# A change to a kernel

A Trainium2 kernel in Tile for eight cores. Each change is traced through the code before it is run; then its result is given, and at the end why.

## The inputs

From the reference program:

~~~python
D_MODEL = 1024
BATCH = 1
SEQ = 2048
DEPTH = 2
HEAD_DIM = 64
ATTN_WIDTH = D_MODEL
N_Q_HEADS = ATTN_WIDTH // HEAD_DIM
N_KV_HEADS = N_Q_HEADS // 4
Q_PER_KV = N_Q_HEADS // N_KV_HEADS
KV_WIDTH = N_KV_HEADS * HEAD_DIM
WINDOW = 128
ATTN_BLOCK = 128
D_INNER = D_MODEL
SSM_HEAD_DIM = 64
N_SSM_HEADS = D_INNER // SSM_HEAD_DIM
N_SSM_GROUPS = 2
SSM_HEADS_PER_GROUP = N_SSM_HEADS // N_SSM_GROUPS
D_STATE = 128
CONV_WIDTH = 4
CHUNK = 128
CONV_CH = D_INNER + 2 * N_SSM_GROUPS * D_STATE
MIX_WIDTH = ATTN_WIDTH + D_INNER
IN_SPLITS = tuple(int(s) for s in np.cumsum([ATTN_WIDTH, KV_WIDTH, KV_WIDTH, ATTN_WIDTH, D_INNER, CONV_CH]))
IN_WIDTH = IN_SPLITS[-1] + N_SSM_HEADS
DEEPNORM_ALPHA = (2.0 * DEPTH) ** 0.25
DEEPNORM_BETA = (8.0 * DEPTH) ** -0.25
LN_EPS = 1e-5
RMS_EPS = 1e-5
kernel_name = "hybrid_swa_sink_ssd_deepnorm"
_drawn_inputs = setup_float32
def setup_float32(seed: int = 0) -> dict:
    key = jax.random.key(0)
    ks = jax.random.split(key, 12)
    f32 = jnp.float32
    x = jax.random.normal(ks[0], (BATCH, SEQ, D_MODEL), f32)
    w_in = jax.random.normal(ks[1], (DEPTH, D_MODEL, IN_WIDTH), f32) * D_MODEL ** -0.5
    conv_w = jax.random.normal(ks[2], (DEPTH, CONV_WIDTH, CONV_CH), f32) * CONV_WIDTH ** -0.5
    conv_b = jax.random.normal(ks[3], (DEPTH, CONV_CH), f32) * 0.02
    dt0 = jnp.exp(jax.random.uniform(ks[4], (DEPTH, N_SSM_HEADS), f32) * (jnp.log(0.1) - jnp.log(0.001)) + jnp.log(0.001))
    dt_bias = dt0 + jnp.log(-jnp.expm1(-dt0))
    a_log = jnp.log(jax.random.uniform(ks[5], (DEPTH, N_SSM_HEADS), f32, 1.0, 16.0))
    d_skip = 1.0 + 0.1 * jax.random.normal(ks[6], (DEPTH, N_SSM_HEADS), f32)
    ssm_norm_w = 1.0 + 0.02 * jax.random.normal(ks[7], (DEPTH, D_INNER), f32)
    sinks = jax.random.normal(ks[8], (DEPTH, N_Q_HEADS), f32)
    w_out = jax.random.normal(ks[9], (DEPTH, MIX_WIDTH, D_MODEL), f32) * (MIX_WIDTH ** -0.5 * DEEPNORM_BETA)
    ln_g = 1.0 + 0.02 * jax.random.normal(ks[10], (DEPTH, D_MODEL), f32)
    ln_b = 0.02 * jax.random.normal(ks[11], (DEPTH, D_MODEL), f32)
    return {"x": x, "w_in": w_in, "conv_w": conv_w, "conv_b": conv_b, "dt_bias": dt_bias,
            "a_log": a_log, "d_skip": d_skip, "ssm_norm_w": ssm_norm_w, "sinks": sinks,
            "w_out": w_out, "ln_g": ln_g, "ln_b": ln_b}
def setup_float32(seed=0):
    import zlib
    import numpy as np
    out = dict(_drawn_inputs(seed))
    spreads = {}
    factors = {'conv_b': 5.864, 'ssm_norm_w': 8.0, 'sinks': 67.087}
    for name, (base, spread) in spreads.items():
        noise = np.random.default_rng([zlib.crc32(name.encode()), seed]).standard_normal(out[name].shape)
        drawn = base * np.exp(spread * noise) if base else spread * noise
        out[name] = __import__('jax').numpy.asarray(drawn.astype(out[name].dtype))
    for name, factor in factors.items():
        out[name] = (out[name] * factor).astype(out[name].dtype)
    return out
def setup_inputs():
    return {k: jnp.asarray(v).astype(jnp.bfloat16) for k, v in setup_float32(0).items()}
~~~

## The kernel

This version passes the check below. Parts that the changes do not touch are left out, as marked.

~~~python
import numpy as np
import ml_dtypes
import concourse.bass as bass
import concourse.tile as tile
from concourse import mybir
F32 = mybir.dt.float32
BF16 = mybir.dt.bfloat16
U8 = mybir.dt.uint8
ALU = mybir.AluOpType
ACTF = mybir.ActivationFunctionType
AX = mybir.AxisListType
GROUPS = [list(range(8))]
ALPHA = (2.0 * 2) ** 0.25
NBUF = 8
MANUAL = {mybir.EngineType.PE}
def input_shard_spec():
    return {}
def _constants():
    p = np.arange(128)
    bf = ml_dtypes.bfloat16
# ... lines 21 to 30 left out
    core = np.zeros((8, 128, 8), np.float32)
    for k in range(8):
        core[k, :, 0] = 0.0 if k == 0 else 1.0
        core[k, :, 4] = 1.0e30 if k == 0 else 0.0
        for t in range(3):
            if k > 0:
                core[k, 3 * (k - 1) + t, 1 + t] = 1.0
    return {"cbf": cbf, "cf": cf, "core": core}
def kernel(tc, ins, outs):
    nc = tc.nc
    V, S, G, T, SY = nc.vector, nc.scalar, nc.gpsimd, nc.tensor, nc.sync
    cons = {k: nc.inline_tensor(v, name="c_" + k) for k, v in _constants().items()}
    x, w_in, w_out = ins["x"], ins["w_in"], ins["w_out"]
    out = outs[0]
    from contextlib import ExitStack
    with ExitStack() as st:
        cp = st.enter_context(tc.sbuf_pool(name="const", bufs=1))
        wp = st.enter_context(tc.sbuf_pool(name="wts", bufs=NBUF))
        lp = st.enter_context(tc.sbuf_pool(name="layer", bufs=1))
        sp = st.enter_context(tc.sbuf_pool(name="work", bufs=2))
        pmm = st.enter_context(tc.psum_pool(name="pmm", bufs=4))
        psS = st.enter_context(tc.psum_pool(name="psS", bufs=1))
        ptp = st.enter_context(tc.psum_pool(name="ptp", bufs=2))
        pid_s = SY.partition_id()
        pid_g = G.partition_id()
        def mm_tile():
            return pmm.tile([128, 512], F32, name="mm", tag="mm")
        def tp_tile():
            return ptp.tile([128, 1024], BF16, name="tp", tag="tp")
        xtok = [lp.tile([128, 1024], BF16, name=f"xtok{b}", tag=f"xtok{b}") for b in range(2)]
        for b in range(2):
            SY.dma_start(out=xtok[b][:], in_=x[0, bass.ds(pid_s * 256 + 128 * b, 128), :])
        cbf = cp.tile([128, 512], BF16, name="cbf")
        S.dma_start(out=cbf[:], in_=cons["cbf"][:, :])
        cf = cp.tile([128, 512], F32, name="cf")
        S.dma_start(out=cf[:], in_=cons["cf"][:, :])
        dist = cf[:, 0:128]
# ... lines 68 to 76 stand in the diff
            i = wnext[0]
            if i >= len(WCH):
                return
            wnext[0] += 1
            l, c0 = WCH[i]
            if c0 >= 0:
                t = wp.tile([128, 8, 512], BF16, name="w", tag="w")
                src = w_in[l, :, c0:c0 + 512].rearrange("(k p) c -> p k c", p=128)
                n = 8 // parts
                for q in range(parts):
                    SY.dma_start(out=t[:, q * n:(q + 1) * n, :], in_=src[:, q * n:(q + 1) * n, :])
            else:
                r0 = (-1 - c0) * 512
                t = wp.tile([128, 4, 1024], BF16, name="w", tag="w")
                SY.dma_start(out=t[:], in_=w_out[l, r0:r0 + 512, :].rearrange("(c p) m -> p c m", p=128))
            wtile[(l, c0)] = t
        load_next(4)
# ... lines 94 to 109 stand in the diff
            V.tensor_scalar(t[:], t[:], 0.5, None, ALU.mult)
            return t
        brow = load_brow(0)
        for _ in range(NBUF - 2):
            load_next()
# ... lines 115 to 124 stand in the diff
                for k in range(4):
                    G.affine_select(out=d[:, k * 12 + t0:k * 12 + t1, :],
                                    in_=cwb[:, l * 48 + k * 12 + t0:l * 48 + k * 12 + t1].unsqueeze(2)
                                    .to_broadcast([128, t1 - t0, 128]),
# ... lines 129 to 144 stand in the diff
            prev = lp.tile([128, 8, 128], BF16, name="prev", tag="prev")
            outs_ = [kvall, stin, prev]
            if l == 0:
                outs_.append(lp.tile([24, 1024], BF16, name="halo_n", tag="halo1"))
            cm = tc.collective(replica_groups=GROUPS, shared_outs=[t[:] for t in outs_], sems=len(outs_))
            return cm, cm.__enter__(), outs_
        def exchange(cc, i, dst, src, **how):
            inc = cc.remote_dma_broadcast_einops(dst[:], src, remote_sem=cc.sems[i], **how)
            cc.wait_inc(cc.sems[i], inc, acquire=[dst[:]])
        def v_project(l, xT, vsb, b):
            wkv = wtile[(l, 1024)]
            ps = mm_tile()
            for k in range(8):
                T.matmul(ps[:, 0:256], lhsT=xT[:, k, 4 + 128 * b:132 + 128 * b],
                         rhs=wkv[:, k, 256:512], start=k == 0, stop=k == 7)
            S.copy(vsb[:, b, :], ps[:, 0:256])
        def k_project(l, xT, kT, kTs):
            wkv = wtile[(l, 1024)]
            for kp in range(2):
                ps = mm_tile()
                for k in range(8):
                    T.matmul(ps[:, :256], lhsT=wkv[:, k, kp * 128:(kp + 1) * 128], rhs=xT[:, k, 4:260],
                             start=k == 0, stop=k == 7)
                V.tensor_copy(kT[:, kp, :], ps[:, :256])
                S.copy(kTs[64:128, kp, :], ps[0:64, :256])
                S.copy(kTs[0:64, kp, :], ps[64:128, :256])
        def zs_project(l, xT, gzs, b, n):
            wz = wtile[(l, 2560 + 512 * n)]
            ps = mm_tile()
            for k in range(8):
                T.matmul(ps[:], lhsT=xT[:, k, 4 + 128 * b:132 + 128 * b], rhs=wz[:, k, :],
                         start=k == 0, stop=k == 7)
# ... lines 177 to 213 stand in the diff
                t = lp.tile([128, 1024], BF16, name=tag, tag=tag)
                G.dma_start(out=t[:], in_=ins[nm][l].partition_broadcast(128))
                return t
            def bch(ap):
                return ap.unsqueeze(2).to_broadcast([128, 16, 64])
            def bc8(ap):
                return ap.unsqueeze(2).to_broadcast([128, 8, 64])
            def bc2(ap):
                return ap.unsqueeze(1).to_broadcast([128, 2, 16])
            kT = lp.tile([128, 2, 256], BF16, name="kT", tag="kT")
            kTs = lp.tile([128, 2, 256], BF16, name="kTs", tag="kTs")
            vsb = lp.tile([128, 2, 256], BF16, name="vsb", tag="vsb")
            gzs = lp.tile([128, 2, 1024], BF16, name="gzs", tag="gzs")
            if l == 0:
                v_project(l, xT, vsb, 0)
            else:
                v_project(l, xT, vsb, 0)
                zs_project(l, xT, gzs, 0, 0)
                zs_project(l, xT, gzs, 0, 1)
                ln_T_prev(1)
# ... lines 234 to 239 stand in the diff
            hm = lp.tile([128, 768], BF16, name="hm", tag="hm")
            G.tensor_copy(hm[:, 512:768], vsb[:, 1, :])
            G.tensor_copy(hm[:, 0:256].rearrange("p (a t) -> p a t", a=2), kT[:, :, 128:256])
            G.tensor_copy(hm[:, 256:512].rearrange("p (a t) -> p a t", a=2), kTs[:, :, 128:256])
            exchange(cc, 0, kvall, hm[:], repeat="R p f -> S p R f")
            if l == 1:
                diag = build_diag(1)
                brow = load_brow(1)
            wnb, lng, lnb = bcd("ssm_norm_w", "wnb"), bcd("ln_g", "lng"), bcd("ln_b", "lnb")
            diagD = lp.tile([128, 8, 128], BF16, name="diagD", tag="diagD")
            G.affine_select(out=diagD[:], in_=dcol[:, l, :].unsqueeze(2).to_broadcast([128, 8, 128]),
                            compare_op=ALU.is_equal, fill=0.0, base=0, pattern=[[0, 8], [-1, 128]],
                            channel_multiplier=1)
            wdt = wdt2[:, l]
            pd = mm_tile()
            for b in range(2):
                for k in range(8):
                    T.matmul(pd[:, b * 16:b * 16 + 16], lhsT=xT[:, k, 4 + 128 * b:132 + 128 * b], rhs=wdt[:, k, :],
                             start=k == 0, stop=k == 7)
            u = sp.tile([128, 2, 16], F32, name="u", bufs=1)
            V.tensor_tensor(u[:], pd[:, 0:32].rearrange("p (b h) -> p b h", b=2), bc2(bf[:, 0, l, :]), ALU.add)
            e1 = sp.tile([128, 2, 16], F32, name="e1", bufs=1)
            V.scalar_tensor_tensor(e1[:], u[:], -1.0, u[:], ALU.mult, ALU.min)
            S.activation(e1[:], e1[:], ACTF.Exp)
            S.activation(e1[:], e1[:], ACTF.Ln, bias=1.0)
            dt = lp.tile([128, 2, 16], F32, name="dt", tag="dt")
            V.scalar_tensor_tensor(dt[:], u[:], 0.0, e1[:], ALU.max, ALU.add)
            dA = lp.tile([128, 2, 16], F32, name="dA", tag="dA")
            V.tensor_tensor(dA[:], dt[:], bc2(ae[:, l, :]), ALU.mult)
            dAb = lp.tile([128, 2, 16], BF16, name="dAb", tag="dAb")
            V.tensor_copy(dAb[:], dA[:])
            ex = lp.tile([128, 3, 2, 16], F32, name="ex", tag="ex")
            ecs, dte, cdec = ex[:, 0], ex[:, 1], ex[:, 2]
            dd0 = lp.tile([128, 16], F32, name="dd0", tag="dd0")
            def cumsums():
                pc = mm_tile()
                for i in range(3):
                    T.matmul(pc[:, i * 32:(i + 1) * 32], lhsT=cf[:, 128 + i * 128:256 + i * 128],
                             rhs=dA[:].rearrange("p b h -> p (b h)"), start=True, stop=True)
                S.activation(ex[:].rearrange("p a b h -> p (a b h)"), pc[:, 0:96], ACTF.Exp)
                V.tensor_tensor(dd0[:], dte[:, 0, :], cdec[:, 1, :], ALU.mult)
            def halo_cols():
                ph = mm_tile()
                for k in range(8):
                    T.matmul(ph[:, k * 3:(k + 1) * 3], lhsT=halo24[:, k * 128:(k + 1) * 128], rhs=sel[:],
                             start=True, stop=True)
                if l == 0:
                    V.tensor_copy(xT[:, :, 1:4], ph[:, 0:24].rearrange("p (k t) -> p k t", k=8))
                else:
                    fb = sp.tile([128, 8], F32, name="fb", bufs=1)
                    V.tensor_scalar(fb[:], lnc[:, 8:16], flag, None, ALU.mult)
                    for k in range(8):
                        V.tensor_scalar(xT[:, k, 1:4], ph[:, k * 3:(k + 1) * 3], lnc[:, k:k + 1],
                                        fb[:, k:k + 1], ALU.mult, ALU.add)
            xsT = lp.tile([128, 8, 256], BF16, name="xsT", tag="xsT")
            bcT = lp.tile([128, 4, 256], BF16, name="bcT", tag="bcT")
            xrs = {}
            def xproj(c):
                wx = wtile[(l, 3584 + 512 * (c // 4))]
                ps = mm_tile()
                o = (c % 4) * 128
                for k in range(8):
                    T.matmul(ps[:, :259], lhsT=wx[:, k, o:o + 128], rhs=xT[:, k, 1:260],
                             start=k == 0, stop=k == 7)
                xr = sp.tile([128, 260], BF16, name="xr", bufs=3)
                S.copy(xr[:, 0:259], ps[:, :259])
                xrs[c] = xr
                if c % 4 == 3:
                    load_next()
            def xconv(c):
                xr = xrs.pop(c)
                pcv = mm_tile()
                T.matmul(pcv[:, :256], lhsT=brow[:, c * 128:(c + 1) * 128], rhs=ones[:], start=True, stop=False)
                for t in range(4):
                    T.matmul(pcv[:, :256], lhsT=diag[:, t * 12 + c, :], rhs=xr[:, t:t + 256],
                             start=False, stop=t == 3)
                th = sp.tile([128, 256], BF16, name="th", bufs=3)
                S.activation(th[:], pcv[:, :256], ACTF.Tanh)
                dst = xsT[:, c, :] if c < 8 else bcT[:, c - 8, :]
                V.scalar_tensor_tensor(dst, th[:], 1.0, pcv[:, :256], ALU.add, ALU.mult)
            qTs = [lp.tile([128, 4, 256], BF16, name=f"qT{kp}", tag=f"qT{kp}") for kp in range(2)]
            def q_tile(kp, g):
                wq = wtile[(l, 512 * kp)]
                ps = mm_tile()
                for k in range(8):
                    T.matmul(ps[:, :256], lhsT=wq[:, k, g * 128:(g + 1) * 128],
                             rhs=xT[:, k, 4:260], start=k == 0, stop=k == 7)
                S.activation(qTs[kp][:, g, :], ps[:, :256], ACTF.Copy, scale=-0.125)
                if g == 3:
                    load_next()
# ... lines 330 to 333 left out
            def att_a(kp, b, gp):
# ... lines 335 to 364 left out
                for s in range(2):
                    V.copy_predicated(Ss[s][:, :, 0:128], mask_u8, Ss[s][:, :, 128:256])
                    for gi in range(2):
# ... lines 368 to 372 left out
                        S.activation(P[:, i, :], pe[:, i, :], ACTF.Exp, bias=mx[:, j:j + 1], scale=-1.0,
                                     accum_out=sm[:, j:j + 1])
                acc[kp, b, gp] = P
            def att_b(kp, b, gp):
                P = acc.pop((kp, b, gp))
                tp = tp_tile()
                for i in range(4):
                    T.transpose(tp[:, i * 128:(i + 1) * 128], P[:, i, :], ident)
                tv = tp[:, 0:512].rearrange("p (i t) -> p i t", i=4)
                po = sp.tile([128, 4, 128], BF16, name="po")
                pp = sp.tile([128, 4, 128], BF16, name="pp")
                V.tensor_tensor(po[:], tv, le_b.unsqueeze(1).to_broadcast([128, 4, 128]), ALU.mult)
                V.tensor_tensor(pp[:], tv, gt_b.unsqueeze(1).to_broadcast([128, 4, 128]), ALU.mult)
                acc[kp, b, gp, 1] = (po, pp)
            an = {}
            def att_c(kp, b, gp):
                kv = 2 * kp + gp
                po, pp = acc.pop((kp, b, gp, 1))
                if gp == 0:
                    acc[kp, b, "av"] = mm_tile()
                av = acc[kp, b, "av"]
                vprev = (vsb[:, 0, kv * 64:(kv + 1) * 64] if b == 1
                         else kvh[:, 512 + kv * 64:512 + (kv + 1) * 64])
                for s in range(2):
                    for gi in range(2):
                        i, j = 2 * s + gi, 4 * gp + 2 * gi + s
                        o = av[:, j * 64:(j + 1) * 64]
                        T.matmul(o, lhsT=po[:, i, :], rhs=vsb[:, b, kv * 64:(kv + 1) * 64],
                                 start=True, stop=False)
                        T.matmul(o, lhsT=pp[:, i, :], rhs=vprev, start=False, stop=True)
                if gp == 1:
                    mx, sm = acc[kp, b]
                    es = sp.tile([128, 8], F32, name="es")
                    V.tensor_tensor(es[:], bf[:, 3, l, 8 * kp:8 * kp + 8], mx[:], ALU.add)
                    S.activation(es[:], es[:], ACTF.Exp)
# ... lines 408 to 414 stand in the diff
            gzt = {}
            def za_tile(kp, g):
                wz = wtile[(l, 1536 + 512 * kp)]
                if g == 0:
                    gzt[kp] = lp.tile([128, 4, 256], BF16, name=f"gz{kp}", tag=f"gz{kp}")
                ps = mm_tile()
                for k in range(8):
                    T.matmul(ps[:, :256], lhsT=wz[:, k, g * 128:(g + 1) * 128],
                             rhs=xT[:, k, 4:260], start=k == 0, stop=k == 7)
                th = sp.tile([128, 256], BF16, name="th", bufs=3)
                S.activation(th[:], ps[:, :256], ACTF.Tanh, scale=0.5)
                V.scalar_tensor_tensor(gzt[kp][:, g, :], th[:], 1.0, ps[:, :256], ALU.add, ALU.mult)
                if g == 3:
                    load_next()
            def gate(kp, b):
                tp = tp_tile()
                for g in range(4):
                    T.transpose(tp[:, g * 128:(g + 1) * 128],
                                an[kp, b][:, 2 * g:2 * g + 2, :].rearrange("p h d -> p (h d)"), ident)
                V.tensor_tensor(attT[kp][:, :, b * 128:(b + 1) * 128], tp[:, 0:512].rearrange("p (g t) -> p g t", g=4),
                                gzt[kp][:, :, b * 128:(b + 1) * 128], ALU.mult)
            xdt, btok = {}, {}
            def b_tok(c):
                tb = tp_tile()
                for g in range(2):
                    T.transpose(tb[:, g * 128:(g + 1) * 128], bcT[:, g, c * 128:(c + 1) * 128], ident)
                bt = sp.tile([128, 256], BF16, name="btok")
                S.copy(bt[:], tb[:, 0:256])
                btok[c] = bt
            def x_tok(c):
                tp = tp_tile()
                for k in range(8):
                    T.transpose(tp[:, k * 128:(k + 1) * 128], xsT[:, k, c * 128:(c + 1) * 128], ident)
                a = lp.tile([128, 16, 64], BF16, name=f"xdt{c}", tag=f"xdt{c}")
# ... lines 449 to 491 left out
            def decay_q(c, q4):
                hs = slice(q4 * 4, q4 * 4 + 4)
                R = sp.tile([128, 4, 128], BF16, name="R", tag="R", bufs=2)
                G.affine_select(out=R[:], in_=dAb[:, c, hs].unsqueeze(2).to_broadcast([128, 4, 128]),
                                compare_op=ALU.is_ge, fill=0.0, base=0, pattern=[[0, 4], [1, 128]],
                                channel_multiplier=-1)
                ps = mm_tile()
                T.matmul(ps[:], lhsT=gt_b, rhs=R[:].rearrange("p h t -> p (h t)"), start=True, stop=True)
                lx = sp.tile([128, 4, 128], BF16, name="lx", tag="b1", bufs=4)
                S.activation(lx[:].rearrange("p h t -> p (h t)"), ps[:], ACTF.Exp)
                V.tensor_tensor(mid[:, 16 * c + q4 * 4:16 * c + q4 * 4 + 4, :], lx[:],
                                cbms[c][:, q4 // 2, :].unsqueeze(1).to_broadcast([128, 4, 128]), ALU.mult)
# ... lines 504 to 517 left out
            def y_off(c, g):
# ... lines 519 to 523 left out
                t1 = sp.tile([128, 8, 64], BF16, name="t1", tag="b1", bufs=4)
                V.tensor_tensor(t1[:], po_[:].rearrange("p (h d) -> p h d", h=8), bc8(ecs[:, c, hs]), ALU.mult)
                t1s[c, g] = t1
            def y_all(c, g):
                if g == 0:
                    gts[c] = sp.tile([128, 2, 512], BF16, name="gt", tag="b2", bufs=3)
                    sss[c] = sp.tile([128, 2], F32, name="ss")
                gt, ss = gts[c], sss[c]
                py = mm_tile()
                for k in range(4):
                    T.matmul(py[:, k * 128:(k + 1) * 128], lhsT=xsT[:, 4 * g + k, c * 128:(c + 1) * 128],
                             rhs=diagD[:, 4 * g + k, :], start=k == 0, stop=False)
                for h in range(8):
                    T.matmul(py[:, h * 64:(h + 1) * 64], lhsT=mid[:, 16 * c + g * 8 + h, :],
                             rhs=xdt[c][:, g * 8 + h, :], start=False, stop=False)
                T.matmul(py[:], lhsT=ident, rhs=t1s[c, g][:].rearrange("p h d -> p (h d)"), start=False, stop=True)
                V.tensor_tensor(gt[:, g, :], py[:], gzs[:, c, g * 512:(g + 1) * 512], ALU.mult)
                sq = sp.tile([128, 512], BF16, name="sq", tag="b1", bufs=4)
                S.activation(sq[:], gt[:, g, :], ACTF.Square, accum_out=ss[:, g:g + 1])
            gns = {}
            def y_norm(c):
                gt, ss = gts[c], sss[c]
                V.tensor_scalar(ss[:], ss[:], 1.0 / 512, 4.0e-5, ALU.mult, ALU.add)
                rs = sp.tile([128, 2], F32, name="rs")
                G.tensor_tensor(rs[:], ss[:], neghalf[:], ALU.pow)
                gn = sp.tile([128, 1024], BF16, name="gn", tag="b2", bufs=3)
                for g in range(2):
                    V.scalar_tensor_tensor(gn[:, g * 512:(g + 1) * 512], gt[:, g, :], rs[:, g:g + 1],
                                           wnb[:, g * 512:(g + 1) * 512], ALU.mult, ALU.mult)
                gns[c] = gn
            def y_T(c):
                tp = tp_tile()
                for k in range(8):
# ... lines 557 to 574 stand in the diff
                    V.scalar_tensor_tensor(r[:, n * 512:(n + 1) * 512], xtok[b][:, n * 512:(n + 1) * 512],
                                           float(ALPHA), ps[:], ALU.mult, ALU.add)
                    V.bn_stats(bst[:, n, :], r[:, n * 512:(n + 1) * 512])
            def ln_stats(b):
                r, bst = rr[b]
                mv = sp.tile([128, 2], F32, name="mv")
                V.bn_aggr(mv[:], bst[:].rearrange("p a b -> p (a b)"))
                rstd = sp.tile([128, 1], F32, name="rstd")
                V.tensor_scalar(rstd[:], mv[:, 1:2], 1.0e-5, None, ALU.add)
                G.tensor_tensor(rstd[:], rstd[:], neghalf[:, 0:1], ALU.pow)
                return r, mv, rstd
            nrms = {}
            def ln_mid(b):
                r, mv, rstd = ln_stats(b)
                nrm = sp.tile([128, 1024], BF16, name="nrm", tag="nrm")
                V.tensor_scalar(nrm[:], r[:], mv[:, 0:1], rstd[:], ALU.subtract, ALU.mult)
                nrms[b] = nrm
                if b == 1:
                    exchange(cc, 3, ex_outs[3], nrm[125:128, :], repeat="R p f -> S (R p) f")
            def ln_T(b):
                nrm = nrms[b]
                tp = tp_tile()
                for k in range(8):
                    T.transpose(tp[:, k * 128:(k + 1) * 128], nrm[:, k * 128:(k + 1) * 128], ident)
                for k in range(8):
                    dst = xT_n[:, k, 4 + 128 * b:132 + 128 * b]
                    src = tp[:, k * 128:(k + 1) * 128]
                    if k % 2:
                        S.activation(dst, src, ACTF.Identity, bias=lnc[:, 8 + k:9 + k], scale=lnc[:, k:k + 1])
                    else:
                        V.tensor_scalar(dst, src, lnc[:, k:k + 1], lnc[:, 8 + k:9 + k], ALU.mult, ALU.add)
            def ln_last(b):
                r, mv, rstd = ln_stats(b)
                obf = lp.tile([128, 1024], BF16, name=f"ob{b}", tag=f"xdt{b}")
                for n in range(2):
                    cs = slice(n * 512, (n + 1) * 512)
                    ob = obf[:, cs]
                    V.tensor_scalar(ob, r[:, cs], mv[:, 0:1], rstd[:], ALU.subtract, ALU.mult)
                    V.tensor_tensor(ob, ob, lng[:, cs], ALU.mult)
                    V.tensor_tensor(ob, ob, lnb[:, cs], ALU.add)
                    exchange(fcc, 2 * b + n, fins[2 * b + n], ob, repeat="R p f -> S p R f")
                    ov = out[0].rearrange("(r b p) d -> b p r d", r=8, b=2)[b]
# ... lines 617 to 733 stand in the diff
            if last:
                cm.__exit__(None, None, None)
                fins = [wp.tile([128, 8, 512], BF16, name="fin", tag="w") for _ in range(3)]
                fd = lp.tile([128, 48, 128], BF16, name="fin3", tag="diag")
                fins.append(fd[:, 0:32, :].rearrange("p a t -> p (a t)").rearrange("p (r t) -> p r t", r=8))
# ... lines 739 to 758 stand in the diff
            for _ in range(4):
                load_next()
            if not last:
                xtok_n = [None, None]
                for b in range(2):
                    xtok_n[b] = lp.tile([128, 1024], BF16, name=f"xtok{b}", tag=f"xtok{b}")
                    G.tensor_tensor(xtok_n[b][:], nrms[b][:], lng[:], ALU.mult)
                    G.tensor_tensor(xtok_n[b][:], xtok_n[b][:], lnb[:], ALU.add)
                ln_T_prev = ln_T
                xT, xtok, halo24 = xT_n, xtok_n, ex_outs[3]
~~~

## The check

Each version is built for the chip and then run in the instruction-level simulator with its race detector on. The run must end, and the outputs must be finite and agree with the reference within bounds. A version can fail by a data race, a semaphore race, a deadlock, NaN or inf, wrong values, a read of memory that it has not written, or a refusal by the build. The simulator fills memory that was never written with NaN and refuses most reads of bytes that still belong to an earlier tile. Tile gives a tile its slot at its first write; tiles of one tag take their slots in the order in which the code first writes them, while other ready work may be reordered; a deadlock over slots is found when the kernel is built.

## Change 1, to the kernel above

~~~diff
--- before.py
+++ after.py
@@ -68,9 +68,10 @@
         ident, le_b, gt_b = cbf[:, 0:128], cbf[:, 128:256], cbf[:, 256:384]
         mask_u8 = cbf[:, 384:512].bitcast(U8).rearrange("p (a t) -> p a t", a=2)
         WCH = []
+        orders = ((1024, 0, 512, 4608, 3584, 4096, 2560, 3072, 1536, 2048),
+                  (1024, 2560, 3072, 0, 512, 4608, 3584, 4096, 1536, 2048))
         for l in range(2):
-            WCH += [(l, c) for c in (1024, 2560, 3072, 0, 4608, 3584, 4096, 512, 1536, 2048)]
-            WCH += [(l, -1 - r) for r in range(4)]
+            WCH += [(l, c) for c in orders[l]] + [(l, -1 - r) for r in range(4)]
         wtile = {}
         wnext = [0]
         def load_next(parts=1):
@@ -94,16 +95,16 @@
         core = cp.tile([128, 8], F32, name="core")
         SY.dma_start(out=core[:], in_=cons["core"][bass.ds(pid_s, 1), :, :].rearrange("o p t -> (o p) t"))
         load_next(2)
-        wdt2 = cp.tile([128, 2, 8, 16], BF16, name="wdt2")
         halo24 = lp.tile([24, 1024], BF16, name="halo24", tag="halo0")
-        for r in range(8):
-            S.dma_start(out=halo24[3 * r:3 * r + 3, :], in_=x[0, r * 256 + 253:r * 256 + 256, :])
+        S.dma_start(out=halo24[:].rearrange("(r t) d -> r t d", r=8),
+                    in_=x[0].rearrange("(r t) d -> r t d", r=8)[:, 253:256, :])
         vrA = cp.tile([120, 128], BF16, name="vrA")
         G.dma_start(out=vrA[0:96, :], in_=ins["conv_w"].rearrange("l k (c p) -> (l k c) p", p=128))
+        wdt2 = cp.tile([128, 2, 8, 16], BF16, name="wdt2")
+        G.dma_start(out=wdt2[:, 0], in_=w_in[0, :, 5120:5136].rearrange("(k p) c -> p k c", p=128))
         b4 = cp.tile([128, 4, 32], BF16, name="b4")
         for i, nm in enumerate(("dt_bias", "a_log", "d_skip", "sinks")):
             G.dma_start(out=b4[:, i, :], in_=ins[nm].rearrange("l h -> (l h)").partition_broadcast(128))
-        S.dma_start(out=wdt2[:, 0], in_=w_in[0, :, 5120:5136].rearrange("(k p) c -> p k c", p=128))
         def load_brow(l):
             t = lp.tile([1, 1536], BF16, name="brow", tag="brow")
             G.dma_start(out=t[:], in_=ins["conv_b"][l].rearrange("(o c) -> o c", o=1))
@@ -115,10 +116,6 @@
         vrB = cp.tile([16, 128], BF16, name="vrB")
         G.dma_start(out=vrB[0:8, :], in_=ins["ln_g"][0].rearrange("(c p) -> c p", p=128))
         G.dma_start(out=vrB[8:16, :], in_=ins["ln_b"][0].rearrange("(c p) -> c p", p=128))
-        tp = tp_tile()
-        T.transpose(tp[:, :96], vrA[0:96, :], ident[:96, :96])
-        cwb = cp.tile([128, 96], BF16, name="cwb")
-        V.tensor_scalar(cwb[:], tp[:, :96], 0.5, None, ALU.mult)
         def build_diag(l):
             d = lp.tile([128, 48, 128], BF16, name="diag", tag="diag")
             for t0, t1 in ((8, 12), (0, 8)):
@@ -129,16 +126,6 @@
                                     compare_op=ALU.is_equal, fill=0.0, base=0, pattern=[[0, t1 - t0], [-1, 128]],
                                     channel_multiplier=1)
             return d
-        xT = lp.tile([128, 8, 260], BF16, name="xT", tag="xT")
-        for b in range(2):
-            tp = tp_tile()
-            for k in range(8):
-                T.transpose(tp[:, k * 128:(k + 1) * 128], xtok[b][:, k * 128:(k + 1) * 128], ident)
-            tv = tp[:].rearrange("p (k t) -> p k t", k=8)
-            if b == 0:
-                V.tensor_copy(xT[:, :, 4:132], tv)
-            else:
-                S.copy(xT[:, :, 132:260], tv)
         def open_exchange(l):
             kvall = lp.tile([128, 8, 768], BF16, name="kvall", tag="kvall")
             stin = lp.tile([128, 8, 132], BF16, name="stin", tag="stin")
@@ -177,37 +164,22 @@
             th = sp.tile([128, 512], BF16, name="th5", tag="b1", bufs=4)
             S.activation(th[:], ps[:], ACTF.Tanh, scale=0.5)
             V.scalar_tensor_tensor(gzs[:, b, n * 512:(n + 1) * 512], th[:], 1.0, ps[:], ALU.add, ALU.mult)
+        region = st.enter_context(tc.manual_schedule(engines=MANUAL))
         ones = cp.tile([1, 256], BF16, name="ones")
         V.memset(ones[:], 1.0)
-        bigrow = cp.tile([1, 256], BF16, name="bigrow")
-        V.tensor_scalar(bigrow[:], ones[:], core[0:1, 4:5], None, ALU.mult)
-        sel = cp.tile([24, 3], BF16, name="sel")
-        V.tensor_copy(sel[:], core[0:24, 1:4])
-        flag = core[:, 0:1]
-        bf = cp.tile([128, 4, 2, 16], F32, name="bf")
-        V.tensor_copy(bf[:].rearrange("p a l h -> p (a l h)"), b4[:].rearrange("p a h -> p (a h)"))
-        ae = cp.tile([128, 2, 16], F32, name="ae")
-        S.activation(ae[:], bf[:, 1], ACTF.Exp)
-        V.tensor_scalar(ae[:], ae[:], -1.0, None, ALU.mult)
-        nsink = cp.tile([128, 2, 16], F32, name="nsink")
-        V.tensor_scalar(nsink[:], bf[:, 3], -1.0, None, ALU.mult)
-        dcol = cp.tile([128, 2, 8], F32, name="dcol")
-        for a in range(2):
-            V.tensor_copy(dcol[64 * a:64 * a + 64], bf[64 * a:64 * a + 64, 2].rearrange(
-                "p l (k a) -> p l k a", a=2)[:, :, :, a])
-        neghalf = cp.tile([128, 2], F32, name="neghalf")
-        V.memset(neghalf[:], -0.5)
-        tp = tp_tile()
-        T.transpose(tp[:, :16], vrB[:], ident[:16, :16])
-        lnc = cp.tile([128, 16], F32, name="lnc")
-        V.tensor_copy(lnc[:], tp[:, :16])
-        alibi = cp.tile([128, 16, 128], F32, name="alibi")
-        for h in range(16):
-            V.tensor_scalar(alibi[:, h, :], dist, float(2.0 ** (-8.0 * (h + 1) / 16)), None, ALU.mult)
-        S.dma_start(out=wdt2[:, 1], in_=w_in[1, :, 5120:5136].rearrange("(k p) c -> p k c", p=128))
+        warm = cp.tile([1, 8], F32, name="warm")
+        S.activation(warm[:], ones[:, 0:8], ACTF.Exp)
+        xT = lp.tile([128, 8, 260], BF16, name="xT", tag="xT")
+        for b in range(2):
+            tp = tp_tile()
+            for k in range(8):
+                T.transpose(tp[:, k * 128:(k + 1) * 128], xtok[b][:, k * 128:(k + 1) * 128], ident)
+            tv = tp[:].rearrange("p (k t) -> p k t", k=8)
+            if b == 0:
+                V.tensor_copy(xT[:, :, 4:132], tv)
+            else:
+                S.copy(xT[:, :, 132:260], tv)
         cm, cc, ex_outs = open_exchange(0)
-        diag = build_diag(0)
-        region = st.enter_context(tc.manual_schedule(engines=MANUAL))
         for l in range(2):
             last = l == 1
             def bcd(nm, tag):
@@ -234,6 +206,38 @@
             k_project(l, xT, kT, kTs)
             v_project(l, xT, vsb, 1)
             load_next()
+            if l == 0:
+                tp = tp_tile()
+                T.transpose(tp[:, :96], vrA[0:96, :], ident[:96, :96])
+                cwb = cp.tile([128, 96], BF16, name="cwb")
+                V.tensor_scalar(cwb[:], tp[:, :96], 0.5, None, ALU.mult)
+                diag = build_diag(0)
+                bigrow = cp.tile([1, 256], BF16, name="bigrow")
+                V.tensor_scalar(bigrow[:], ones[:], core[0:1, 4:5], None, ALU.mult)
+                sel = cp.tile([24, 3], BF16, name="sel")
+                V.tensor_copy(sel[:], core[0:24, 1:4])
+                flag = core[:, 0:1]
+                bf = cp.tile([128, 4, 2, 16], F32, name="bf")
+                V.tensor_copy(bf[:].rearrange("p a l h -> p (a l h)"), b4[:].rearrange("p a h -> p (a h)"))
+                ae = cp.tile([128, 2, 16], F32, name="ae")
+                S.activation(ae[:], bf[:, 1], ACTF.Exp)
+                V.tensor_scalar(ae[:], ae[:], -1.0, None, ALU.mult)
+                nsink = cp.tile([128, 2, 16], F32, name="nsink")
+                V.tensor_scalar(nsink[:], bf[:, 3], -1.0, None, ALU.mult)
+                dcol = cp.tile([128, 2, 8], F32, name="dcol")
+                for a in range(2):
+                    V.tensor_copy(dcol[64 * a:64 * a + 64], bf[64 * a:64 * a + 64, 2].rearrange(
+                        "p l (k a) -> p l k a", a=2)[:, :, :, a])
+                neghalf = cp.tile([128, 2], F32, name="neghalf")
+                V.memset(neghalf[:], -0.5)
+                alibi = cp.tile([128, 16, 128], F32, name="alibi")
+                for h in range(16):
+                    V.tensor_scalar(alibi[:, h, :], dist, float(2.0 ** (-8.0 * (h + 1) / 16)), None, ALU.mult)
+                G.dma_start(out=wdt2[:, 1], in_=w_in[1, :, 5120:5136].rearrange("(k p) c -> p k c", p=128))
+                tp = tp_tile()
+                T.transpose(tp[:, :16], vrB[:], ident[:16, :16])
+                lnc = cp.tile([128, 16], F32, name="lnc")
+                V.tensor_copy(lnc[:], tp[:, :16])
             if l == 1:
                 cm, cc, ex_outs = open_exchange(l)
             kvall, stin, prev = ex_outs[:3]
@@ -408,7 +412,7 @@
                     den = sp.tile([128, 8], F32, name="den")
                     V.tensor_tensor(den[:], sm[:], es[:], ALU.add)
                     V.reciprocal(den[:], den[:])
-                    a_ = sp.tile([128, 8, 64], BF16, name="an", bufs=3)
+                    a_ = sp.tile([128, 8, 64], BF16, name="an", bufs=4)
                     V.scalar_tensor_tensor(a_[:], av[:].rearrange("p (h d) -> p h d", h=8), 0.5,
                                            den[:].unsqueeze(2).to_broadcast([128, 8, 64]), ALU.mult, ALU.mult)
                     an[kp, b] = a_
@@ -557,18 +561,18 @@
                     T.transpose(tp[:, k * 128:(k + 1) * 128], gns[c][:, k * 128:(k + 1) * 128], ident)
                 S.copy(ssmT[:, :, c * 128:(c + 1) * 128], tp[:].rearrange("p (k t) -> p k t", k=8))
             ops, rr = {}, {}
-            def out_half(b, n, half):
-                if half == 0:
+            def out_part(b, n, i0, i1):
+                if i0 == 0:
                     ops[b, n] = (psS.tile([128, 512], F32, name=f"S{n}", tag=f"S{n}") if b == 0 else mm_tile())
                 ps = ops[b, n]
-                for i in range(8 * half, 8 * half + 8):
+                for i in range(i0, i1):
                     if i < 8:
                         lh = attT[i // 4][:, i % 4, b * 128:(b + 1) * 128]
                     else:
                         lh = ssmT[:, i - 8, b * 128:(b + 1) * 128]
                     T.matmul(ps[:], lhsT=lh, rhs=wtile[(l, -1 - i // 4)][:, i % 4, n * 512:(n + 1) * 512],
                              start=i == 0, stop=i == 15)
-                if half == 1:
+                if i1 == 16:
                     if n == 0:
                         rr[b] = (sp.tile([128, 1024], F32, name="r", tag="f4"), sp.tile([128, 2, 6], F32, name="bst"))
                     r, bst = rr[b]
@@ -617,117 +621,102 @@
                     SY.dma_start(out=ov[:, :, cs], in_=fins[2 * b + n][:])
             for g in range(4):
                 q_tile(0, g)
-            cumsums()
             att_a(0, 1, 0)
             halo_cols()
-            xproj(8)
-            xproj(9)
-            xconv(8)
+            q_tile(1, 0)
+            q_tile(1, 1)
             att_b(0, 1, 0)
             att_a(0, 1, 1)
-            xproj(10)
-            xconv(9)
-            att_c(0, 1, 0)
+            q_tile(1, 2)
+            q_tile(1, 3)
+            cumsums()
             halo_kv()
-            xproj(11)
-            xconv(10)
-            att_b(0, 1, 1)
-            xproj(0)
-            xconv(11)
-            att_a(0, 0, 0)
-            att_c(0, 1, 1)
-            xproj(1)
-            xconv(0)
-            b_tok(0)
-            xproj(2)
-            xconv(1)
-            att_b(0, 0, 0)
-            att_a(0, 0, 1)
-            xproj(3)
-            xconv(2)
-            att_c(0, 0, 0)
-            b_tok(1)
-            xproj(4)
-            xconv(3)
-            att_b(0, 0, 1)
-            xproj(5)
-            xconv(4)
-            att_c(0, 0, 1)
-            xproj(6)
-            xconv(5)
-            xproj(7)
-            xconv(6)
-            q_tile(1, 0)
-            xconv(7)
-            q_tile(1, 1)
+            groups = [(0, 1, 0), (0, 1, 1), (1, 1, 0), (1, 1, 1), (0, 0, 0), (0, 0, 1), (1, 0, 0), (1, 0, 1)]
+            tiles = [8, 9, 10, 11, 0, 1, 2, 3, 4, 5, 6, 7]
+            seq = []
+            for i, c in enumerate(tiles):
+                seq.append((xproj, c))
+                if i > 0:
+                    seq.append((xconv, tiles[i - 1]))
+            seq.append((xconv, tiles[-1]))
+            att_c(*groups[0])
+            att_b(*groups[1])
+            pos = 0
+            for i in range(2, 9):
+                if i < 8:
+                    att_a(*groups[i])
+                take = 4 if i in (2, 5) else 3
+                part = seq[pos:pos + take]
+                pos += take
+                part[0][0](part[0][1])
+                part[1][0](part[1][1])
+                att_c(*groups[i - 1])
+                for f, c in part[2:]:
+                    f(c)
+                if i == 5:
+                    b_tok(0)
+                if i == 6:
+                    b_tok(1)
+                if i < 8:
+                    att_b(*groups[i])
+            for f, c in seq[pos:]:
+                f(c)
+            zs_project(l, xT, gzs, 1, 0)
             x_tok(0)
             x_tok(1)
-            q_tile(1, 2)
             xd0 = x_decay(G, 0, dd0[:])
             xd1 = x_decay(V, 1, dte[:, 1, :])
-            q_tile(1, 3)
+            zs_project(l, xT, gzs, 1, 1)
             if l == 0:
                 zs_project(l, xT, gzs, 0, 0)
+            load_next()
             send_states(xd0, xd1)
             mid = lp.tile([128, 48, 128], BF16, name="mid", tag="diag")
             s0 = mid[:, 32:40, :].rearrange("p a t -> p (a t)").rearrange("p (h d) -> p h d", h=16)
             prev1 = mid[:, 40:48, :].rearrange("p a t -> p (a t)").rearrange("p (h d) -> p h d", h=16)
-            att_a(1, 1, 0)
-            zs_project(l, xT, gzs, 1, 0)
+            if l == 0:
+                zs_project(l, xT, gzs, 0, 1)
             load_next()
             decay_cb(0)
-            att_b(1, 1, 0)
-            att_a(1, 1, 1)
-            if l == 0:
-                zs_project(l, xT, gzs, 0, 1)
-            zs_project(l, xT, gzs, 1, 1)
-            load_next()
             decay_cb(1)
-            att_c(1, 1, 0)
+            za_tile(0, 0)
+            decay_q(0, 0)
+            za_tile(0, 1)
+            decay_q(0, 1)
+            za_tile(0, 2)
+            decay_q(0, 2)
             scan()
-            att_b(1, 1, 1)
-            att_a(1, 0, 0)
-            za_tile(0, 0)
-            za_tile(0, 1)
-            decay_q(0, 0)
-            decay_q(0, 1)
-            att_c(1, 1, 1)
-            att_b(1, 0, 0)
-            att_a(1, 0, 1)
-            za_tile(0, 2)
             za_tile(0, 3)
-            decay_q(0, 2)
             decay_q(0, 3)
-            att_c(1, 0, 0)
             late = lp.tile([128, 16, 256], BF16, name="late", tag="kvall")
             attT = [late[:, 0:4], late[:, 4:8]]
             ssmT = late[:, 8:16]
+            za_tile(1, 0)
+            gate(0, 0)
+            decay_q(1, 0)
+            za_tile(1, 1)
+            gate(0, 1)
+            decay_q(1, 1)
             own_state()
-            att_b(1, 0, 1)
-            za_tile(1, 0)
-            za_tile(1, 1)
-            gate(0, 0)
-            att_c(1, 0, 1)
-            decay_q(1, 0)
-            decay_q(1, 1)
-            gate(0, 1)
             za_tile(1, 2)
+            decay_q(1, 2)
             za_tile(1, 3)
+            decay_q(1, 3)
+            out_part(0, 0, 0, 4)
+            gate(1, 0)
+            out_part(0, 1, 0, 4)
+            gate(1, 1)
             prev_state()
             y_off(0, 0)
             y_off(0, 1)
-            gate(1, 0)
-            decay_q(1, 2)
-            decay_q(1, 3)
-            out_half(0, 0, 0)
+            out_part(0, 0, 4, 8)
             y_all(0, 0)
-            gate(1, 1)
             y_all(0, 1)
-            out_half(0, 1, 0)
+            out_part(0, 1, 4, 8)
             y_off(1, 0)
             y_off(1, 1)
             y_norm(0)
-            out_half(1, 0, 0)
+            out_part(1, 0, 0, 8)
             y_all(1, 0)
             y_T(0)
             y_all(1, 1)
@@ -739,20 +728,20 @@
                 cm = tc.collective(replica_groups=GROUPS, shared_outs=[t[:] for t in fins], sems=4)
                 fcc = cm.__enter__()
             y_norm(1)
-            out_half(0, 0, 1)
-            out_half(0, 1, 1)
-            y_T(1)
-            out_half(1, 1, 0)
+            out_part(0, 0, 8, 16)
+            out_part(0, 1, 8, 16)
             if last:
                 ln_last(0)
-                out_half(1, 0, 1)
-                out_half(1, 1, 1)
-                ln_last(1)
             else:
                 xT_n = lp.tile([128, 8, 260], BF16, name="xT_n", tag="xT")
                 ln_mid(0)
-                out_half(1, 0, 1)
-                out_half(1, 1, 1)
+            y_T(1)
+            out_part(1, 1, 0, 8)
+            out_part(1, 0, 8, 16)
+            out_part(1, 1, 8, 16)
+            if last:
+                ln_last(1)
+            else:
                 ln_T(0)
                 ln_mid(1)
             cm.__exit__(None, None, None)
~~~

### Trace

1. Hunks in order.
- `orders`: per-layer weight order in `WCH` (pool tag "w", 8 slots).
- The eight `halo24` loads become one DMA through rearranged patterns. `wdt2[:, 0]` moves from the S queue to the G queue.
- The `cwb` transpose, `xT` fill, small constants, `alibi`, `lnc` and `build_diag(0)` move. The manual PE region opens earlier, and `warm` is new.
- The moved constants return under `if l == 0:` after `v_project(l, xT, vsb, 1)`.
- "an" goes from 3 to 4 slots.
- `out_half` becomes `out_part(b, n, i0, i1)` (banks S0, S1 and "mm").
- The PE program is reordered: attention groups, `seq`, `zs_project`, `za_tile`, `decay_q`, gates, `out_part`.
- The tail is reordered around `ln_last`/`ln_mid`.

2. Weights, layer 0. Loads 0..7 are 1024, 0, 512, 4608, 3584, 4096, 2560, 3072. Load 8 follows the last `v_project` (slot of 1024). Load 9 follows `q_tile(0, 3)` and load 10 follows `q_tile(1, 3)`. Loads 11, 12 and 13 follow `xproj` 11, 3 and 7 (slots of 4608, 3584, 4096). Load 14 comes after `zs_project` (1,0) and (0,0), in the slot of 2560; load 15 after (1,1) and (0,1), in the slot of 3072. `za_tile` adds 16 and 17, and the four at the end are 18..21. Every slot's last reader precedes its refill in PE order.

3. Weights, layer 1. Loads 14..21 are 1024, 2560, 3072, 0, 512, 4608, 3584, 4096. Load 22 (1536) follows the last use of 1024. Load 23 (2048) takes the slot of 0, last read in `q_tile(0, 3)`; the slot of 2560 is held, since `zs_project(l, xT, gzs, 1, 0)` still reads it after all the convolutions. Does PE need load 23 or later before that read? Up to there PE reads only loads 15 and 17..21, already resident. Load 24 likewise takes the slot of 512, last read in `q_tile(1, 3)`, and `za_tile` and `out_part` come after both. No cycle; all 28 chunks are loaded before their use.

4. `seq` has 1 + 22 + 1 = 24 entries. Trips i = 2..8 take 4, 3, 3, 4, 3, 3, 3 = 23, and the final loop takes `xconv(7)`. Trip 2 is xproj 8, xproj 9, xconv 8, xproj 10; trip 3 is xconv 9, xproj 11, xconv 10; trip 5 is xconv 0, xproj 2, xconv 1, xproj 3. At most two `xr` tiles are pending, against bufs=3. `b_tok(0)` in trip 5 reads `bcT` planes 0 and 1, made by xconv 8 and 9 in trips 2 and 3. `b_tok(1)` is later still.

5. Attention. The order is a0 b0 a1 c0 b1, then a2 c1 b2 up to c7. Each `att_c` pops `po` and `pp` before the next `att_b` makes a pair. Pairs (0,1), (1,1), (0,0), (1,0) leave four `an` tiles alive until the gates: is the tag large enough? `bufs=4` covers exactly four. One "mm" slot holds `av` at a time, leaving three. `q_tile(1, g)` for all g precedes groups with kp = 1.

6. Gates and output. `gate(0, 0)` follows `za_tile(0, 3)`, and `out_part(0, 0, 0, 4)` reads only `attT[0]`. The range 4..8 follows `gate(1, 0)`, and 8..16 follows `y_T(0)`. `start=i == 0` and `stop=i == 15` still fire once per group. S0 and S1 are now open across `prev_state`, whose lines are left out; nothing printed shows it using them. `y_off(1, 0)` also ran with S0 and S1 open before the change. For b = 1, two "mm" slots are held, `y_T(1)` uses "tp", and the groups close in turn.

7. Moved constants. `ones` is set before `warm` and `bigrow`. `bf` and `ae` are made before the `dt` work; `dcol` before `diagD`; `cwb` before `build_diag(0)`; `lnc` before `ln_T`. `wdt2[:, 0]` is still loaded whole, and `wdt2[:, 1]` is loaded in layer 0. `warm` reads written bytes and is never read. The closures find their names assigned before their calls.

8. Tail. `ln_last(0)` opens `ob0` on tag "xdt0", whose last reader, `y_all(0, 1)`, is earlier in PE order. `ln_mid(0)` needs only `rr[0]`. `xT_n` is first written in `ln_T(0)`, after every read of `xT`. This hunk orders itself through the tiles.

9. The halo load:
`S.dma_start(out=halo24[:].rearrange("(r t) d -> r t d", r=8), in_=x[0].rearrange(...)[:, 253:256, :])`.
Shapes agree: both sides are [8, 3, 1024], and row 253 + t of each 256-row block is the intended source. The destination tile is [24, 1024] BF16, 2048 bytes per partition. As a pattern it is r with a step of three rows, t with a step of one row, d with a step of one element. Where does t = 1 land? The Trainium skill's DMA page says an SBUF-side pattern whose non-leading dim steps whole partitions builds and runs but mis-addresses: the partition comes from dim 0 only, and later steps run inside that partition's row.

10. By that rule, for r = 0, t = 0 fills partition 0 bytes 0..2047; t = 1 goes to partition 0 bytes 2048..4095, past the tile; t = 2 goes to 4096..6143. For r = 3 all three rows go to partition 9, and for r = 7 to partition 21. Could the two leading dims be one run of 24 rows? The destination is written with r in dim 0 and t in a later dim, and it has no shape register. The removed code, `halo24[3 * r:3 * r + 3, :]`, kept partitions in dim 0.

11. Who else writes `halo24` partitions 1, 2, 4, 5, ..., 23? No printed line does. The first reader is `T.matmul(ph[:, k * 3:(k + 1) * 3], lhsT=halo24[:, k * 128:(k + 1) * 128], rhs=sel[:], ...)` in `halo_cols`, over all 24 partitions. Sixteen of them are unwritten, and a zero in `sel` does not cancel a NaN. The stray 4096 bytes also lie in whatever follows the tile. If the simulator instead walks the pattern flat over partitions, this load is right; the page measures the chip only.

12. Weighing: weights, slots, accumulation groups and constants close on printed lines, with the S0/S1 window partly unseen. The halo pattern is the one place where a stated rule is broken, on every schedule. The forecast is a read of never-written bytes (or a write past the tile) at `halo24`; a refusal of the pattern by the build, or a flat walk and a pass, remain possible.

Verdict before the run: it reads memory that it has not written, or goes out of bounds (chance of passing: 42 in 100).

### Result

The version read memory that it had not written, or went out of bounds.

~~~text
concourse.bass_interp.WorkerFailure: Worker process crashed during simulation: 1 (exit code 1), 2 (exit code 1), 3 (exit code 1), 4 (exit code 1), 5 (exit code 1), 6 (exit code 1), 8 (exit code 1)
Worker 1 raised ValueError: halo24_137: access pattern [[3072, 8], [1, 3072]] at element offset 0, with 2-byte elements, spans bytes [0, 6144) of each partition, counted from the tensor's first byte there, but the tensor's bytes there are [0, 2048). On trn2 a run past the end does not wrap into the next partition: it lands on whatever is allocated after the tensor in the same one. Keep the access inside the tensor, or allocate one tensor that covers the whole range
(The other workers' errors are in this exception's `raised`, and on stderr.)
~~~

## Trying a fix

Steps 9 and 10 found this fault. The message's `[[3072, 8], [1, 3072]]` is their pattern with t and d merged, and its 6144 bytes against 2048 are their three rows in one partition. The repair needs one load per r, with partitions in dim 0 alone.

~~~diff
--- before.py
+++ after.py
@@ -97,6 +97,6 @@
         load_next(2)
         halo24 = lp.tile([24, 1024], BF16, name="halo24", tag="halo0")
-        S.dma_start(out=halo24[:].rearrange("(r t) d -> r t d", r=8),
-                    in_=x[0].rearrange("(r t) d -> r t d", r=8)[:, 253:256, :])
+        for r in range(8):
+            S.dma_start(out=halo24[3 * r:3 * r + 3, :], in_=x[0, r * 256 + 253:r * 256 + 256, :])
         vrA = cp.tile([120, 128], BF16, name="vrA")
         G.dma_start(out=vrA[0:96, :], in_=ins["conv_w"].rearrange("l k (c p) -> (l k c) p", p=128))
~~~

Each load writes three partitions of 2048 bytes, so eight loads fill all 24 partitions before `halo_cols` reads them, and nothing passes the tile's end. The patch adds no tile and no bytes. The risk is a fault that the early stop hid, such as one from S0 and S1 open across the unprinted `prev_state`. This leaves a moderate doubt. Chance of passing: 77 in 100.

The patched version passed the check.

The run confirms that the halo load was the only fault the check could find; the S0 and S1 window and the fourth `an` tile brought none. The patched version was not run on a chip. The patch cures the fault and gives up only the merging of eight loads into one. "The repair needs one load per r" is too strong: layer 0 uses three of the 24 rows on each core, none on core 0, so one `[3, 1024]` load with a matching selector for that layer could serve, if core 0 too loads three valid rows for its zero selector to multiply.

## Why change 1 failed

The rule that decides the case is in the Trainium skill's DMA page: the partition of an SBUF-side pattern comes from dim 0 alone, and every later dim runs on inside that partition. Before the change each load named a slice of three partitions, so dim 0 stepped them and each row stayed within its own partition.

On a chip the load would also go wrong (not run): by that page 4096 bytes would land in unrelated SBUF on each of eight partitions, and sixteen halo partitions would stay unwritten.

The trace in hindsight. The forecast was right, and for the right cause. Step 9 decided it by asking where t = 1 lands, and step 10 gave the span.

Step 3, "PE reads only loads 15 and 17..21", is false: in layer 1 `v_project` and `k_project` read 1024 (load 14) and `zs_project(l, xT, gzs, 0, 1)` reads 3072 (load 16). Both are also resident, so the conclusion holds. Step 8, "needs only `rr[0]`", is false: `ln_stats` also reads `neghalf`, set in layer 0.

The result settles step 11's doubt: the simulator does not walk the pattern flat. Step 6 on `prev_state`, and step 8 on the last reader of "xdt0", rest partly on left-out lines; the patched version keeps both orders and passed.

To carry over. When a DMA reads or writes SBUF through a rearranged tile, as when several loads are merged into one, check that only dim 0 of the on-chip pattern steps partitions (a destination walked through a DGE shape register is exempt), and compare the bytes of the remaining dims with the tile's bytes per partition.
